# A change to a kernel

A Trainium2 kernel in raw Bass. Each change is traced through the code before it is run; then its result is given, and at the end why.

## The inputs

From the reference program:

~~~python
D_MODEL = 1024
BATCH = 1
SEQ = 512
DEPTH = 2
DEC_BATCH = 8
DEC_SEQ = 8
PAST_LEN = 512
PAGE_SIZE = 128
N_MIXERS = 2
N_FOX_LAYERS = (DEPTH + 1) // 2
N_MLSTM_LAYERS = DEPTH // 2
FOX_HEADS = 16
FOX_HEAD_DIM = D_MODEL // FOX_HEADS
FOX_Q_BLOCK = 128
FOX_IN = 3 * D_MODEL + FOX_HEADS
MLSTM_HEADS = 8
MLSTM_DV = D_MODEL // MLSTM_HEADS
MLSTM_DK = MLSTM_DV // 2
MLSTM_CHUNK = 64
MLSTM_IN = 2 * MLSTM_HEADS * MLSTM_DK + 2 * D_MODEL + 2 * MLSTM_HEADS
MOE_GROUPS = 4
MOE_EXPERTS_PER_GROUP = 8
MOE_EXPERTS = MOE_GROUPS * MOE_EXPERTS_PER_GROUP
MOE_TOP_K = 2
MOE_HIDDEN = 256
RMS_EPS = 1e-6
F32 = jnp.float32
kernel_name = 'hybrid_fox_mlstm_hmoe_step'
~~~

The reference program's inputs, by name, type and shape:

~~~text
x_prompt: float32 [1, 512, 1024]
x_sample: float32 [8, 8, 1024]
cache_k: float32 [1, 40, 128, 16, 64]
cache_v: float32 [1, 40, 128, 16, 64]
cache_logf: float32 [1, 40, 128, 16]
page_table: int32 [8, 4]
state_C: float32 [1, 8, 8, 64, 128]
state_n: float32 [1, 8, 8, 64]
state_m: float32 [1, 8, 8]
norm_mix: float32 [2, 1024]
norm_ffn: float32 [2, 1024]
norm_final: float32 [1024]
fox_w_in: float32 [1, 1024, 3088]
fox_b_f: float32 [1, 16]
fox_w_out: float32 [1, 1024, 1024]
mlstm_w_in: float32 [1, 1024, 3088]
mlstm_b_i: float32 [1, 8]
mlstm_b_f: float32 [1, 8]
mlstm_head_norm: float32 [1, 8, 128]
mlstm_w_out: float32 [1, 1024, 1024]
moe_w_group: float32 [2, 1024, 4]
moe_b_group: float32 [2, 4]
moe_w_router: float32 [2, 1024, 32]
moe_b_router: float32 [2, 32]
moe_w_gate: float32 [2, 32, 1024, 256]
moe_w_up: float32 [2, 32, 1024, 256]
moe_w_down: float32 [2, 32, 256, 1024]
~~~

## The kernel

This version passes the check below. Parts that the changes do not touch are left out, as marked.

~~~python
from contextlib import ExitStack
import numpy as np
import concourse.bass as bass
from concourse import mybir
F32 = mybir.dt.float32
I32 = mybir.dt.int32
U32 = mybir.dt.uint32
ALU = mybir.AluOpType
ACT = mybir.ActivationFunctionType
AX = mybir.AxisListType.X
P = 128
D = 1024
KC = D // P
PROMPT, SB, SS = 512, 8, 8
SAMP = SB * SS
NT = PROMPT // P + 1
TOK = PROMPT + SAMP
ROWS = [P] * (NT - 1) + [SAMP]
# ... lines 19 to 24 left out
GROUPS, PER, EXP, HID = 4, 8, 32, 256
LG = GROUPS + EXP
SLOT = 64
GW = 32
GTILES = P // GW
STATIC = EXP // 2
MORE = 18
# ... lines 32 to 36 left out
NOWHERE = 2.0 ** 16
# ... lines 38 to 84 left out
    def __init__(self, eng, sem, base=0):
        self.eng, self.sem, self.base, self.n = eng, sem, base, 0
# ... lines 87 to 94 left out
def trunk(nc, i, o):
    with ExitStack() as ctx:
# ... lines 97 to 101 left out
        def sem(name):
            while len(taken) <= len(phases):
                taken.append([])
            taken[len(phases)].append(name)
            return sets[len(phases) % 2][len(taken[len(phases)]) - 1]
        def sb(name, shape, dt=F32, where=ctx):
            return where.enter_context(nc.sbuf_tensor(name, shape, dt))
        ps = ctx.enter_context(nc.psum_tensor("ps", [P, 8, 512], F32))
        psf = ps[:].rearrange("p b n -> p (b n)")
# ... lines 111 to 113 left out
        x_dram = nc.dram_tensor("x_rows", (TOK, D), F32, kind="Internal").ap()
# ... lines 115 to 125 left out
        half = sb("half", [P, 1])
# ... lines 127 to 136 left out
        back_in = [[lasting(f"back_in{layer}_{n}") for n in range(NT)] for layer in range(2)]
# ... lines 138 to 140 left out
        gl_in, last_gain = lasting("gl_in"), []
        BEGUN = ((0, 1), (0, 2))
        def project_tile(pe, layer, w, n, chunks):
            for c in chunks:
                pe.wait_ge(out_in[c], 16 * (layer + 1))
# ... lines 146 to 148 left out
        def idle_products(pe, count, bank):
            for _ in range(count):
                pe.matmul(ps[:, bank, :], ident, const("ones")[:, 0:512], start=True, stop=True)
# ... lines 152 to 191 left out
        def fox_project(pages, arena, qT, kT, v, tri):
# ... lines 193 to 279 left out
            def load_gain(eng, layer, k, landed):
                g = i["norm_ffn" if k else "norm_mix"]
                eng.dma_start(gains[:, 2 * layer + k, :], g[layer, :].rearrange("(p c) -> p c", c=KC)).then_inc(landed, 16)
# ... lines 283 to 285 left out
            def sp_(sp):
                for n in ORDER:
                    src = i["x_prompt"][0, n * P:(n + 1) * P, :] if n < L else i["x_sample"].rearrange("b s d -> (b s) d")
                    sp.dma_start(x[0:ROWS[n], n, :], src).then_inc(x_in[n], 16)
                sp.wait_ge(zeroed, 3)
                sp.dma_start(wf[:, :, 0:FH], w_view[:, :, 3 * D:3 * D + FH]).then_inc(wf_in, 16)
# ... lines 292 to 544 left out
            def unit_sum(dve, unit, k):
# ... lines 546 to 550 left out
                for dst, cols in places(unit, u, m):
                    ins = dve.scalar_tensor_tensor(dst, ps[:, bank, cols], scale_of(unit), src[:, cols], ALU.mult, ALU.add)
# ... lines 553 to 558 left out
            def act_(act):
# ... lines 560 to 564 left out
                for n in ORDER:
                    r = ROWS[n]
# ... lines 567 to 578 left out
            def dve_(dve):
# ... lines 580 to 583 left out
                def mean(at):
                    n = ORDER[at]
                    dve.wait_ge(squared, at + 1)
                    dve.tensor_scalar(ms[:, n:n + 1], sq[:, n:n + 1], 1.0 / D, EPS, ALU.mult, ALU.add).then_inc(meaned, 1)
                def scale(at):
                    n = ORDER[at]
                    r = ROWS[n]
                    dve.wait_ge(rooted, at + 1)
                    dve.tensor_scalar(rows[0:r, n, :], x[0:r, n, :], rstd[0:r, n:n + 1], None, ALU.mult).then_inc(scaled, 1)
                def keep(at):
                    n = ORDER[at]
                    r = ROWS[n]
# ... lines 596 to 655 left out
                def keep_keys(n):
                    r = ROWS[n]
# ... lines 658 to 675 left out
            phases.append(dict(sp=sp_, pool=pool_, pe=pe_, act=act_, dve=dve_))
# ... lines 677 to 679 left out
        def fox_attention(part, qT, kT, v, pages, w0):
# ... lines 681 to 695 left out
            kpg = [part("kpg").rearrange("p (g n) -> p g n", g=NPAGE), x[:, 0:NPAGE, :],
                   part("qT", NPAGE * D).rearrange("p (g n) -> p g n", g=NPAGE)]
            vpg = [t.rearrange("p (g n) -> p g n", g=NPAGE)
                   for t in (part("vpg"), part("kT", NPAGE * D), part("sc", NPAGE * D))]
            RING = len(kpg)
# ... lines 701 to 717 left out
            k_in, v_in = [sem(f"dk_in{u}") for u in range(RING)], [lasting(f"dv_in{u}") for u in range(RING)]
# ... lines 719 to 726 left out
            def sp_(sp):
# ... lines 728 to 746 left out
                def keys_in(b):
                    for g in range(NPAGE):
                        load_page(sp, i["cache_k"], kpg[b % RING], pages, b, g, k_in[b % RING])
# ... lines 750 to 772 left out
            def pool_(pool):
# ... lines 774 to 785 left out
                for h in range(2):
                    r = slice(h * FD, (h + 1) * FD)
# ... lines 788 to 793 left out
                for u in range(2):
                    r = slice(32 * u, 32 * u + FH)
# ... lines 796 to 799 left out
                def values_in(b):
                    for g in range(NPAGE):
                        load_page(pool, i["cache_v"], vpg[b % RING], pages, b, g, v_in[b % RING])
# ... lines 803 to 820 left out
            def scores(pe, s):
# ... lines 822 to 824 left out
                for h in range(2):
                    r = slice(h * FD, (h + 1) * FD)
# ... lines 827 to 856 left out
            def d_turn_keys(pe, b, pairs):
                for p in pairs:
# ... lines 859 to 861 left out
                    for g in range(NPAGE):
                        mm = pe.transpose(ps[:, p % 4, g * P:(g + 1) * P], kpg[b % RING][:, g, p * P:(p + 1) * P], ident)
# ... lines 864 to 873 left out
            def d_values(pe, b):
                pe.wait_ge(dt_kept, b + 1)
                pe.wait_ge(dts_kept, b + 1)
                pe.wait_ge(v_in[b % RING], 64 * (b // RING + 1))
                if b:
                    pe.wait_ge(do_kept, b)
                for k in range(NPAGE + 1):
                    for g in range(4):
                        src = vpg[b % RING][:, k, :] if k < NPAGE else v[:, NT - 1, :]
# ... lines 883 to 911 left out
            def pe_(pe):
                scores(pe, 0)
                for s in range(STEPS + 2):
# ... lines 915 to 924 left out
                    elif s >= 5:
# ... lines 926 to 933 left out
                    elif s:
                        turn_weights(pe, s - 1)
                for b in range(SB + 1):
                    if 0 < b < SB:
                        pe.wait_ge(k_in[b % RING], 64 * (b // RING + 1))
# ... lines 939 to 951 left out
                    elif b == SB:
# ... lines 953 to 956 left out
            def keep_turned(eng, s, h):
                p, t = divmod(s, QT_)
                eng.wait_ge(t_done, 2 * s + h + 1)
                if p:
                    eng.wait_ge(pv_done, QT_ * (p - 1) + t + 1)
                dst = pT[:, h, 0:t + 1, t * P:(t + 1) * P]
                src = ps[:, 4 + h, 0:(t + 1) * P].rearrange("p (k q) -> p k q", q=P)
                if h:
                    eng.tensor_copy(dst, src).then_inc(t_kept[1], 1)
                else:
                    eng.activation(dst, src, ACT.Copy).then_inc(t_kept[0], 1)
            def act_(act):
# ... lines 969 to 980 left out
                for s in range(STEPS + 3):
                    if 2 <= s < STEPS + 2:
                        keep_turned(act, s - 2, 0)
# ... lines 984 to 1018 left out
            def dve_(dve):
# ... lines 1020 to 1039 left out
                for s in range(STEPS + 3):
                    if s >= 9 and s % QT_ == 1:
                        output((s - 9) // QT_)
                    if 2 <= s < STEPS + 2:
                        keep_turned(dve, s - 2, 1)
# ... lines 1045 to 1051 left out
                def d_keep_keys(b, p):
# ... lines 1053 to 1055 left out
                    elif p == 1:
                        dve.wait_ge(pv_done, QT_ * PAIRS)
                    dve.tensor_copy(KT_[:, p, :], ps[:, p % 4, :]).then_inc(kt_kept[1], 1)
                def d_maximum(b):
# ... lines 1060 to 1063 left out
                    dve.tensor_tensor_reduce(pr[:, b % 2, :], psf[:, 4 * 512:4 * 512 + W], dbias, -1.0, -NEG,
# ... lines 1065 to 1079 left out
                def d_place(b):
                    dve.wait_ge(dot_done, b + 1)
                    for h in range(2):
                        r = slice(h * FD, (h + 1) * FD)
# ... lines 1084 to 1106 left out
            phases.append(dict(sp=sp_, pool=pool_, pe=pe_, act=act_, dve=dve_))
            pa.close()
        def out_and_experts(layer, w):
            tag = f"moe{layer}_"
            mx = ExitStack()
            gain = gains[:, 2 * layer + 1, :]
# ... lines 1113 to 1118 stand in the diff
            spare = turned[:].rearrange("p c t -> p (c t)")
            xg, y = (spare[:, k * D:(k + 2) * D].rearrange("p (s d) -> p s d", s=2) for k in (0, 2))
            sg, hid = spare[:, 4 * D:4 * D + HID], spare[:, 4 * D + HID:4 * D + 2 * HID]
            wr = sb(tag + "wr", [P, KC, SLOT], where=mx)
            lb = sb(tag + "lb", [P, 1], where=mx)
            lT = sb(tag + "lT", [P, NT * P], where=mx)
            oh = lT[:, 0:2 * NT * EXP].rearrange("p (j n e) -> p j n e", j=2, n=NT)
            et = lT[0:1, 0:MORE * EXP].rearrange("p (m e) -> p m e", e=EXP)
# ... lines 1127 to 1131 left out
            c32 = {n: wr[:].rearrange("p c s -> p (c s)")[:, 256 + k * EXP:256 + (k + 1) * EXP] for k, n in enumerate(("ov", "end", "far"))}
            rowsel = sb(tag + "rowsel", [P, 2 * NT, SLOT], where=mx)
            scratch = rowsel[:].rearrange("p k s -> p (k s)")
            picked = scratch[:, 0:2 * NT * EXP].rearrange("p (j n e) -> p j n e", j=2, n=NT)
            mine = scratch[:, 2 * NT * EXP:3 * NT * EXP].rearrange("p (n g k) -> p n g k", n=NT, g=GROUPS)
            e8 = {n: scratch[:, (3 * EXP + k * PER) * NT:(3 * EXP + (k + 1) * PER) * NT].rearrange("p (n k) -> p n k", k=PER)
                  for k, n in enumerate(("en", "ea", "both8"))}
            aT = [scratch[:, k * 2 * P:(k + 1) * 2 * P].rearrange("p (m t) -> p m t", t=P) for k in range(2)]
            tilesel = sb(tag + "tilesel", [P, 2 * NT, 2, EXP], where=mx)
            more_sel = tilesel[:, :, :, 0:MORE]
            more_hit = wr[:].rearrange("p c s -> p (c s)")[:, 0:2 * NT * MORE].rearrange("p (k t) -> p k t", t=MORE)
            row = sb(tag + "row", [P, 2, STATIC], U32, where=mx)
# ... lines 1144 to 1150 stand in the diff
            squared, meaned, rooted = sem(tag + "squared"), sem(tag + "meaned"), sem(tag + "rooted")
            scaled, flipped, gained, kept = sem(tag + "scaled"), sem(tag + "flipped"), sem(tag + "gained"), sem(tag + "kept")
            cleared_, wr_in, lg_done, lT_kept, lg_turned = (sem(tag + "cleared"), sem(tag + "wr_in"), sem(tag + "lg_done"),
                                                            sem(tag + "lT_kept"), sem(tag + "lg_turned"))
            own, to_exp, exped = sem(tag + "own"), sem(tag + "to_exp"), sem(tag + "exped")
# ... lines 1156 to 1162 stand in the diff
            a_ready, at_done, at_kept, y_done = sem(tag + "a_ready"), sem(tag + "at_done"), sem(tag + "at_kept"), sem(tag + "y_done")
            y_kept_a, y_kept_v = sem(tag + "y_kept_a"), sem(tag + "y_kept_v")
            FINE = (SLOTS, STATIC - 1)
            fine_in = {p: [sem(tag + f"fine_in{p}_{u}") for u in range(2)] for p in FINE}
            gu_half = sem(tag + "gu_half")
            more_w, more_x = sem(tag + "more_w"), lasting(tag + "more_x")
            more_out = lasting(tag + "more_out")
# ... lines 1170 to 1192 stand in the diff
                                 i["moe_w_down"][layer, 2 * p + half].rearrange("(p c) n -> p c n", c=2)).then_inc(down_in[p % SLOTS], 16)
# ... lines 1194 to 1199 stand in the diff
                sp.dma_start(wr[:, :, GROUPS:LG], i["moe_w_router"][layer].rearrange("(p c) n -> p c n", c=KC)).then_inc(wr_in, 16)
# ... lines 1201 to 1231 stand in the diff
                        with sp.If(live > 2 * q):
                            sp.wait_ge(y_done, STATIC + q)
                            for half in range(2):
                                e = sp.value_load(ctl[0:1, 2 * q + half:2 * q + half + 1], min_val=0, max_val=EXP - 1)
                                for k, name in enumerate(("moe_w_gate", "moe_w_up")):
                                    sp.dma_start(gu[0][:, half, k], i[name][layer, bass.ds(e, 1)].rearrange("a (p c) n -> p (a c) n", c=KC)
                                                 ).then_inc(more_w, 16)
                                sp.dma_start(wd[0][:, half], i["moe_w_down"][layer, bass.ds(e, 1)].rearrange("a (p c) n -> p (a c) n", c=2)
                                             ).then_inc(more_w, 16)
            def late_(sp):
                sp.wait_ge(scattered, 1)
                for n in range(NT) if layer else (0, 1, L, 2, 3):
                    sp.dma_start(held[n][0:ROWS[n], :], y_dram[2 * n * P:2 * (n * P + ROWS[n]), :].rearrange("(p j) d -> p (j d)", j=2)
                                 ).then_inc(back_in[layer][n], 16)
            def rows_of(k, p):
                return row[:, k, p:p + 1] if p < STATIC else more_row[:, k, p - STATIC:p - STATIC + 1]
            def gather(pool, p, s, landed):
                pool.indirect_dma_start(xg[:, s, :], None, h_dram[layer], bass.IndirectOffsetOnAxis(ap=rows_of(0, p), axis=0),
# ... lines 1250 to 1255 left out
            def pool_(pool):
                pool.memset(wr[:], 0.0).then_inc(cleared_, 1)
                pool.memset(lb[:], 0.0).then_inc(cleared_, 1)
# ... lines 1259 to 1262 left out
                pool.wait_ge(index_ready, 1)
                for p in range(2):
                    gather(pool, p, p, x_in[p])
                for p in range(STATIC):
                    if p + 2 < STATIC:
# ... lines 1268 to 1272 left out
                scatter(pool, STATIC - 1, (STATIC - 1) % 2, y_out[(STATIC - 1) % 2])
                for s in range(2):
                    pool.wait_ge(y_out[s], 16 * (STATIC // 2))
                with pool.If(live > 0):
                    for q in range(MORE // 2):
                        with pool.If(live > 2 * q):
                            pool.wait_ge(xt_done, STATIC + q)
                            gather(pool, STATIC + q, 0, more_x)
                            scatter(pool, STATIC + q, 0, more_out)
                            pool.wait_ge(more_out, 16 * q + 16)
                pool.sem_inc(scattered, 1)
            def multiply_out(pe):
                for c in range(KC):
                    pe.wait_ge(out_in[c], 16 * (layer + 1))
                    for n in range(L):
                        if n in BEGUN[layer] and c < KC // 2:
# ... lines 1289 to 1294 left out
                pe.wait_ge(added, 1)
# ... lines 1296 to 1300 left out
            def flip(pe, n):
                r = ROWS[n]
                pe.wait_ge(scaled, n + 1)
                if n < 2:
                    pe.wait_ge(added, n + 2)
                elif n < L:
                    pe.wait_ge(gained, n - 1)
                else:
                    pe.wait_ge(added, L + 2)
                for c in range(KC):
                    mm = pe.transpose(ps2[:, (1, 2, 1, 2, 0)[n], c * P:c * P + r], rows[0:r, n, c:D:KC], ident[0:r, 0:r])
                mm.then_inc(flipped, 1)
            def logits(pe, n):
                r = ROWS[n]
                pe.wait_ge(gained, n + 1)
                for c in range(KC):
                    half = c % 2
                    mm = pe.matmul(psf[half * SLOT:(half + 1) * SLOT, 6 * 512 + n * P:6 * 512 + n * P + r], wr[:, c, :],
# ... lines 1319 to 1326 stand in the diff
                pe.wait_ge(both_ready, 2)
                pe.matmul(ps[:, 1, 0:(NT + 1) * EXP], const("before"), both[:].rearrange("p n e -> p (n e)"), start=True, stop=False)
                for j, r in enumerate(ROWS):
# ... lines 1330 to 1333 left out
                for k in range(2 * NT):
                    for h in range(2):
                        mm = pe.matmul(ps[h * SLOT:(h + 1) * SLOT, 2, 0:2 * STATIC].rearrange("s (u t) -> s u t", u=2), rowsel[:, k, :],
# ... lines 1337 to 1346 stand in the diff
                for c in range(KC):
                    mm = pe.transpose(psf[:, c * P:(c + 1) * P], xg[:, s, c:D:KC], ident)
                mm.then_inc(xt_done, 1)
            def gate_up(pe, p, s):
                for c in range(KC):
                    if p < STATIC:
# ... lines 1353 to 1359 stand in the diff
                mm.then_inc(gu_done, 1)
            def turn_hidden(pe, p):
                for m in range(2):
                    mm = pe.transpose(ps[:, 4, m * P:(m + 1) * P], hid[:, m:HID:2], ident)
                mm.then_inc(at_done, 1)
            def down(pe, p, s):
                for n in range(2):
                    for m in range(2):
                        for half in range(2):
                            h = slice(half * SLOT, (half + 1) * SLOT)
# ... lines 1370 to 1372 left out
            def pe_(pe):
# ... lines 1374 to 1377 left out
                pe.wait_ge(added, L)
# ... lines 1379 to 1383 left out
                flip(pe, 4)
                logits(pe, 3)
                logits(pe, 4)
# ... lines 1387 to 1396 stand in the diff
                        pe.wait_ge(a_ready, p - 1)
                    gate_up(pe, p, s)
                    if p + 1 < STATIC:
                        pe.wait_ge(x_in[(p + 1) % 2], 16 * ((p + 1) // 2 + 1))
                        turn_rows(pe, p + 1, (p + 1) % 2)
                    if p == STATIC - 1:
# ... lines 1403 to 1405 left out
                    if p:
                        pe.wait_ge(at_kept, p)
                        pe.wait_ge(down_in[(p - 1) % SLOTS], 32 * ((p - 1) // SLOTS + 1))
# ... lines 1409 to 1411 left out
                        down(pe, p - 1, (p - 1) % SLOTS)
                    if p < STATIC - 1:
# ... lines 1414 to 1416 left out
                pe.wait_ge(at_kept, STATIC)
                pe.wait_ge(down_in[(STATIC - 1) % SLOTS], 32 * ((STATIC - 1) // SLOTS + 1))
                pe.wait_ge(y_kept_a, STATIC - 1)
                pe.wait_ge(y_kept_v, STATIC - 1)
                down(pe, STATIC - 1, (STATIC - 1) % SLOTS)
                with pe.If(live > 0):
                    for q in range(MORE // 2):
                        p = STATIC + q
# ... lines 1425 to 1436 left out
            def square(act, n):
                r = ROWS[n]
                act.wait_ge(added, n + 1 if n < L else L + 2)
                act.activation(rows[0:r, n, :], x[0:r, n, :], ACT.Square, accum_out=sq[0:r, n:n + 1]).then_inc(squared, 1)
            def scale(act, n):
                r = ROWS[n]
                act.wait_ge(rooted, n + 1)
                act.activation(rows[0:r, n, :], x[0:r, n, :], ACT.Copy, scale=rstd[0:r, n:n + 1]).then_inc(scaled, 1)
            def silu_gate(act, p):
                act.wait_ge(gu_done, p + 1)
# ... lines 1447 to 1453 left out
            def act_(act):
# ... lines 1455 to 1465 left out
                for p in range(STATIC + 1):
                    if p < STATIC:
# ... lines 1468 to 1475 left out
                with act.If(live > 0):
                    for q in range(MORE // 2):
                        p = STATIC + q
                        with act.If(live > 2 * q):
                            silu_gate(act, p)
                            keep_hidden(act, p)
                            act.wait_ge(y_out[0], 16 * (STATIC // 2))
# ... lines 1483 to 1485 left out
            def mean(dve, n):
                dve.wait_ge(squared, n + 1)
                dve.tensor_scalar(ms[:, n:n + 1], sq[:, n:n + 1], 1.0 / D, EPS, ALU.mult, ALU.add).then_inc(meaned, 1)
            def keep_gained(dve, n):
                r = ROWS[n]
# ... lines 1491 to 1494 left out
            def add_tile(dve, n):
                dve.wait_ge(multiplied, n + 1)
                dve.tensor_tensor(x[:, n, :], x[:, n, :], ps2[:, n, :], ALU.add).then_inc(added, 1)
            def add_samples(dve):
                dve.wait_ge(multiplied, NT)
                for half in range(2):
                    cols = slice(half * 512, half * 512 + 512)
                    dve.tensor_tensor(x[0:SAMP, L, cols], x[0:SAMP, L, cols], ps[half * SAMP:(half + 1) * SAMP, half, :], ALU.add
                                      ).then_inc(added, 1)
            def routes(dve):
# ... lines 1505 to 1513 left out
                def floor_slots(out, val, less):
                    ch(dve.tensor_scalar(out, val, 1.0 / SLOT, -(SLOT / 2 - 0.5 + less) / SLOT, ALU.mult, ALU.add))
                    ch(dve.tensor_scalar(out, out, ROUND, ROUND, ALU.add, ALU.subtract))
                def of_group(ap):
# ... lines 1518 to 1525 stand in the diff
                goh = g4["goh"][:]
                first_max(goh, g, s5["gmax"][:], s5["gtop"][:], g4["ga"][:], const("rev4"), GROUPS)
                ch(dve.tensor_tensor(mine, of_group(goh), ex, ALU.mult))
# ... lines 1529 to 1542 left out
                hot = lT[:, 0:2 * NT * EXP].rearrange("p (k e) -> p k e", e=EXP)
# ... lines 1544 to 1555 left out
                numbers = const("iota_slot").unsqueeze(1).broadcast_to([P, 2 * NT, SLOT])
                rank = s10["r"][:].rearrange("p j n -> p (j n)").unsqueeze(2)
                dve.tensor_tensor(rowsel[:], numbers, rank.broadcast_to([P, 2 * NT, SLOT]), ALU.is_equal).then_inc(sel_ready, 1)
# ... lines 1559 to 1564 left out
                dve.tensor_scalar(row[:].rearrange("s u t -> s (u t)"), ps[:, 2, 0:2 * STATIC], NOWHERE, None, ALU.add).then_inc(index_ready, 1)
# ... lines 1566 to 1568 left out
                ch.step(dve.scalar_tensor_tensor(s10["md"][:], s10["fl"][:], -float(SLOT), s10["r"][:], ALU.mult, ALU.add))
# ... lines 1570 to 1574 left out
                ch.step(dve.tensor_tensor(rowsel[:], numbers, md.broadcast_to([P, 2 * NT, SLOT]), ALU.is_equal))
                ch(dve.tensor_tensor(more_hit, const("iota_tile")[:, EXP:].unsqueeze(1).broadcast_to([P, 2 * NT, MORE]),
                                     tl.broadcast_to([P, 2 * NT, MORE]), ALU.is_equal))
                ch.step(dve.tensor_tensor(more_sel[:, :, 0, :].rearrange("p (j n) e -> p j n e", j=2),
# ... lines 1579 to 1584 stand in the diff
                ch(dve.tensor_copy(ef[:, MORE:], c32["end"][0:1, EXP - 1:EXP]))
                ch(dve.tensor_scalar(ef[:, 0:MORE], ef[:, 0:MORE], float(EXP - 1), None, ALU.min))
                dve.tensor_copy(ctl[:], ef[:]).then_inc(index_ready, 1)
                dve.wait_ge(exped, 2)
                ch.step(dve.tensor_reduce(s5["pg"][:], g4["gb"][:], AX, ALU.add))
                ch(dve.tensor_scalar(s5["den"][:], s5["ex"][:], 1.0, None, ALU.add))
                ch(dve.tensor_tensor(s5["den"][:], s5["den"][:], s5["pg"][:], ALU.mult))
# ... lines 1592 to 1598 stand in the diff
                                  gain.unsqueeze(2).broadcast_to([P, KC, P]), ALU.mult).then_inc(xt_kept, 1)
            def times_up(dve, p):
                dve.wait_ge(silu_done, p + 1)
                dve.tensor_tensor(hid[:], sg[:], ps[:, 2 + p % 2, HID:2 * HID], ALU.mult).then_inc(a_ready, 1)
# ... lines 1603 to 1605 left out
            def dve_(dve):
                dve.memset(lT[:, TOK:], 0.0).then_inc(lT_kept, 1)
                dve.memset(both[:, NT, :], 0.0).then_inc(both_ready, 1)
                dve.wait_ge(x_again, 16 * NT * (layer + 1))
# ... lines 1610 to 1613 left out
                mean(dve, L - 1)
                add_samples(dve)
                keep_gained(dve, 0)
                mean(dve, L)
# ... lines 1618 to 1624 stand in the diff
                    if p + 1 < STATIC:
                        keep_turned(dve, p + 1)
                    if p:
                        s = (p - 1) % 2
# ... lines 1629 to 1632 left out
                with dve.If(live > 0):
                    for q in range(MORE // 2):
                        p = STATIC + q
                        with dve.If(live > 2 * q):
                            keep_turned(dve, p)
                            times_up(dve, p)
                            dve.wait_ge(y_out[0], 16 * (STATIC // 2))
# ... lines 1640 to 1642 left out
            phases.append(dict(sp=sp_, pool=pool_, pe=pe_, act=act_, dve=dve_, clears="act", late=late_))
            mx.close()
        def combine(dve, layer, n, j, combined, at):
            r = ROWS[n]
# ... lines 1647 to 1653 stand in the diff
            L = NT - 1
            HT = TOK // 2
            hnorm = sb("hnorm", [P, D], where=small)
# ... lines 1657 to 1669 left out
            R = slice(0, SAMP)
# ... lines 1671 to 1717 left out
            GATES = 2 * MH * MK + 2 * D
# ... lines 1719 to 1722 left out
            def sp_(sp):
                sp.dma_start(wg[:, :, 0:2 * MH], w_view[:, :, GATES:GATES + 2 * MH]).then_inc(wg_in, 16)
                load_block(sp, 0)
                for at, n in enumerate(ORDER):
                    sp.wait_ge(combined, 2 * (at + 1))
                    sp.dma_start(x_dram[n * P:n * P + ROWS[n], :], x[0:ROWS[n], n, :]).then_inc(x_out, 16)
                load_block(sp, 1)
                load_block(sp, 2)
                sp.dma_start(hnorm[:], i["mlstm_head_norm"].rearrange("a h v -> a (h v)").broadcast_to([P, D])
# ... lines 1732 to 1756 left out
            def pool_(pool):
# ... lines 1758 to 1792 left out
                for n, r in enumerate(ROWS):
# ... lines 1794 to 1802 left out
            def pieces(block):
                return [slice(0, KH)] if block.shape[2] == P else [slice(c, c + 1) for c in range(KH)]
# ... lines 1805 to 1829 left out
            def turn_keys(pe, n):
                r = ROWS[n]
# ... lines 1832 to 1836 left out
            def turn_gates(pe):
                pe.wait_ge(exped, 1)
                pe.wait_ge(kn_kept, NT)
                for n, r in enumerate(ROWS):
                    for k, src in enumerate((a, enm, wk)):
# ... lines 1842 to 1850 left out
            def sample_scores(pe):
                pe.wait_ge(nat_kept, 3)
                pe.wait_ge(qs_ready, 1)
                for h in range(MH):
                    r = slice((h % 2) * MK, (h % 2 + 1) * MK)
# ... lines 1856 to 1883 left out
            def wide_product(pe, pair, k):
# ... lines 1885 to 1896 left out
                for j in range(2):
# ... lines 1898 to 1900 left out
                    elif k == 6:
                        pe.wait_ge(w_summed, 6 * pair + 2 + j + 1)
                    elif pair and k == 0:
                        pe.wait_ge(w_copied, 6 + j + 1)
                    elif pair and k == 1:
                        pe.wait_ge(w_summed, j + 1)
                    elif k == 5:
# ... lines 1908 to 1931 left out
            def fold_gates(pe):
                pe.wait_ge(g_kept, 1)
                for half in range(2):
                    for at, own_columns in ((0, slice(MH, 2 * MH)), (32, slice(0, MH))):
# ... lines 1936 to 1944 left out
            def flip(pe, n):
                at, r = ORDER.index(n), ROWS[n]
# ... lines 1947 to 1949 left out
                for c in range(KC):
                    mm = pe.transpose(ps2[:, at % 2, c * P:c * P + r], rows[0:r, n, c:D:KC], ident[0:r, 0:r])
                mm.then_inc(flipped, 1)
            def pe_(pe):
                idle_products(pe, 7, 5)
                for n in ORDER[0:3]:
                    flip(pe, n)
                    idle_products(pe, 1, 5)
# ... lines 1958 to 1993 left out
            def narrow_places(unit, u, m):
                out, g = (kT, 2 + m) if unit == 0 else (qT, 2 * (unit - 1) + m)
                return [(out[:, g, u * HP:(u + 1) * HP], slice(0, HP)),
                        (out[:, g, PROMPT + u * HS:PROMPT + (u + 1) * HS], slice(HP, HT))]
# ... lines 1998 to 2005 left out
            def act_(act):
                for at, n in enumerate(ORDER):
                    r = ROWS[n]
# ... lines 2009 to 2022 left out
                for unit in range(UNITS):
                    x_bank, y_bank, _ = BANKS[unit]
                    for k, bank in enumerate((x_bank, y_bank, x_bank)):
# ... lines 2026 to 2030 left out
                    for dst, cols in narrow_places(unit, 1, 0):
                        ins = act.activation(dst, ps[:, x_bank, cols], ACT.Copy, scale=narrow_scale(unit))
# ... lines 2033 to 2040 left out
                for k, (hf, m) in enumerate(((0, 0), (1, 1), (0, 1))):
# ... lines 2042 to 2044 left out
                for n, r in enumerate(ROWS):
# ... lines 2046 to 2050 left out
                for k, (hf, m) in enumerate(((0, 0), (1, 1), (0, 1))):
# ... lines 2052 to 2061 left out
                for k, (hf, m) in enumerate(((0, 1), (1, 1), (0, 0))):
# ... lines 2063 to 2068 left out
            def scale(act, at):
                n = ORDER[at]
                r = ROWS[n]
                act.wait_ge(rooted, at + 1)
                act.activation(rows[0:r, n, :], x[0:r, n, :], ACT.Copy, scale=rstd[0:r, n:n + 1]).then_inc(scaled, 1)
            def dve_(dve):
                ch = Chain(dve, own)
                dve.memset(wg[:, :, 2 * MH:GW], 0.0).then_inc(wg_zero, 1)
                def mean(at):
                    n = ORDER[at]
                    dve.wait_ge(squared, at + 1)
                    dve.tensor_scalar(ms[:, n:n + 1], sq[:, n:n + 1], 1.0 / D, EPS, ALU.mult, ALU.add).then_inc(meaned, 1)
                def keep(at):
                    n = ORDER[at]
                    r = ROWS[n]
# ... lines 2084 to 2128 left out
                def unit_sums(unit):
                    x_bank, y_bank, z_bank = BANKS[unit]
                    for k, ((u, m), bank, kept) in enumerate((((0, 1), y_bank, 2), ((1, 1), x_bank, 1), ((0, 0), z_bank, 0))):
                        dve.wait_ge(product, 7 * unit + 4 + k)
                        dve.wait_ge(copied, 4 * unit + kept + 1)
                        for dst, cols in narrow_places(unit, u, m):
                            ins = dve.scalar_tensor_tensor(dst, ps[:, bank, cols], narrow_scale(unit), part_sums[:, kept, cols], ALU.mult, ALU.add)
# ... lines 2136 to 2139 left out
                for b in range(SB):
                    t = slice(PROMPT + b * SS, PROMPT + (b + 1) * SS)
# ... lines 2142 to 2145 left out
                for b in range(SB):
                    t = slice(PROMPT + b * SS, PROMPT + (b + 1) * SS)
# ... lines 2148 to 2203 left out
                for k, (hf, mb) in enumerate(((0, 1), (1, 1), (0, 0), (1, 0))):
# ... lines 2205 to 2208 left out
            phases.append(dict(sp=sp_, pool=pool_, pe=pe_, act=act_, dve=dve_, clears="act"))
# ... lines 2210 to 2240 left out
        def mlstm_cells(qT, kT, knat, vaug, og, nat, carryb, C, qs, ws, tri01, negg_dram, zone, w1):
# ... lines 2242 to 2279 left out
            def sp_(sp):
# ... lines 2281 to 2283 left out
                for n in range(NT):
                    sp.dma_start(x[0:ROWS[n], n, :], x_dram[n * P:n * P + ROWS[n], :]).then_inc(x_again, 16)
# ... lines 2286 to 2310 left out
                pool.tensor_scalar(kwm[:, b % 2, :], knat[R, L, :], const("same", SAMP)[:, b:b + 1], None, ALU.mult
                                   ).then_inc(kwm_ready, 1)
# ... lines 2313 to 2621 left out
        def finish():
# ... lines 2623 to 2629 left out
            def sp_(sp):
                for n in range(NT):
                    sp.wait_ge(ended, n + 1)
                    to = o["y_prompt"][0, n * P:(n + 1) * P, :] if n < L else o["y_sample"].rearrange("b s d -> (b s) d")
                    sp.dma_start(to, rows[0:ROWS[n], n, :]).then_inc(y_out, 16)
# ... lines 2635 to 2643 left out
            def mean(dve, n):
                dve.wait_ge(squared, n + 1)
                dve.tensor_scalar(ms[:, n:n + 1], sq[:, n:n + 1], 1.0 / D, EPS, ALU.mult, ALU.add).then_inc(meaned, 1)
# ... lines 2647 to 2716 left out
~~~

## The check

Each version is built for the chip and then run in the instruction-level simulator with its race detector on. The run must end, and the outputs must be finite and agree with the reference within bounds. A version can fail by a data race, a semaphore race, a deadlock, NaN or inf, wrong values, a read of memory that it has not written, or a refusal by the build. The simulator fills memory that was never written with NaN and refuses most reads of bytes that still belong to an earlier tile.

## Change 1, to the kernel above

~~~diff
--- before.py
+++ after.py
@@ -1113,6 +1113,9 @@
             L = NT - 1
             SLOTS = 3
             gu = {s: sb(tag + f"gu{s}", [P, 2, 2, KC, HID], where=mx) for s in ((2, 0, 1) if layer else (0, 1, 2))}
+            RING = 2 * SLOTS + 1
+            units = [gu[u // 2][:, u % 2] for u in range(2 * SLOTS)]
+            units.append(x[:, 0:4, :].rearrange("p n d -> p (n d)").rearrange("p (k c n) -> p k c n", k=2, c=KC))
             wd = [sb(tag + f"wd{s}", [P, 2, 2, D], where=mx) for s in range(SLOTS - 1)]
             wd.append(rows[:, 0:4, :].rearrange("p (h m) d -> p h m d", h=2))
             xT = rows[:, L, :].rearrange("p (c t) -> p c t", t=P)
@@ -1144,7 +1147,7 @@
             more_row = sb(tag + "more_row", [P, 2, MORE // 2], U32, where=mx)
             held = [gu[n // 4][:].rearrange("p h k c n -> p (h k c n)")[:, n % 4 * 2 * D:(n % 4 + 1) * 2 * D] for n in range(NT)]
             back.append(held)
-            last_gain.append(gu[1][:].rearrange("p h k c n -> p (h k c n)")[:, 2 * D:3 * D])
+            last_gain.append(gu[2][:].rearrange("p h k c n -> p (h k c n)")[:, 2 * D:3 * D])
             ef = sb(tag + "ef", [1, MORE + 1], where=mx)
             ctl = sb(tag + "ctl", [1, MORE + 1], I32, where=mx)
             multiplied, added = sem(tag + "multiplied"), sem(tag + "added")
@@ -1156,7 +1159,8 @@
             both_ready, rank_done, sel_ready, src_done = sem(tag + "both"), sem(tag + "rank"), sem(tag + "sel"), sem(tag + "src")
             index_ready, more_ready, more_done = sem(tag + "index"), sem(tag + "more_ready"), sem(tag + "more_done")
             scattered = lasting(tag + "scattered")
-            gu_in, down_in = [sem(tag + f"gu_in{s}") for s in range(SLOTS)], [sem(tag + f"down_in{s}") for s in range(SLOTS)]
+            x_kept = sem(tag + "x_kept")
+            gu_in, down_in = [sem(tag + f"gu_in{s}") for s in range(SLOTS + 1)], [sem(tag + f"down_in{s}") for s in range(SLOTS)]
             x_in = [lasting(tag + f"x_in{u}") for u in range(2)]
             y_out = [lasting(tag + f"y_out{u}") for u in range(2)]
             xt_done, xt_kept, gu_done, silu_done = sem(tag + "xt_done"), sem(tag + "xt_kept"), sem(tag + "gu_done"), sem(tag + "silu")
@@ -1170,23 +1174,26 @@
             def used(eng):
                 eng.wait_ge(index_ready, 3)
                 return eng.value_load(ctl[0:1, MORE:MORE + 1], min_val=0, max_val=MORE)
-            def load_gate_up(sp, p):
-                for half in range(2):
-                    for k, name in enumerate(("moe_w_gate", "moe_w_up")):
-                        sp.dma_start(gu[p % SLOTS][:, half, k],
-                                     i[name][layer, 2 * p + half].rearrange("(p c) n -> p c n", c=KC)).then_inc(gu_in[p % SLOTS], 16)
-            def load_gate_up_part(sp, p, u):
+            def place(p, half):
+                return units[(2 * p + half) % RING]
+            def freed_by(p, half):
+                return (2 * p + half - RING) // 2 + 1
+            def load_half(sp, p, half):
+                for k, name in enumerate(("moe_w_gate", "moe_w_up")):
+                    sp.dma_start(place(p, half)[:, k], i[name][layer, 2 * p + half].rearrange("(p c) n -> p c n", c=KC)
+                                 ).then_inc(gu_in[p % (SLOTS + 1)], 16)
+            def load_half_part(sp, p, half, u):
                 cs = slice(u * KC // 2, (u + 1) * KC // 2)
-                for half in range(2):
-                    for k, name in enumerate(("moe_w_gate", "moe_w_up")):
-                        sp.dma_start(gu[p % SLOTS][:, half, k, cs, :],
-                                     i[name][layer, 2 * p + half].rearrange("(p c) n -> p c n", c=KC)[:, cs, :]).then_inc(fine_in[p][u], 16)
+                for k, name in enumerate(("moe_w_gate", "moe_w_up")):
+                    sp.dma_start(place(p, half)[:, k, cs, :], i[name][layer, 2 * p + half].rearrange("(p c) n -> p c n", c=KC)[:, cs, :]
+                                 ).then_inc(fine_in[p][u], 16)
+            def whole_halves(p):
+                return {SLOTS: 1, STATIC - 1: 0}.get(p, 2)
             def wait_gate_up(pe, p, c):
-                if p in FINE:
-                    if c % (KC // 2) == 0:
-                        pe.wait_ge(fine_in[p][2 * c // KC], 64)
-                elif c == 0:
-                    pe.wait_ge(gu_in[p % SLOTS], 64 * sum(q not in FINE for q in range(p % SLOTS, p + 1, SLOTS)))
+                if c == 0 and whole_halves(p):
+                    pe.wait_ge(gu_in[p % (SLOTS + 1)], 32 * sum(whole_halves(q) for q in range(p % (SLOTS + 1), p + 1, SLOTS + 1)))
+                if p in FINE and c % (KC // 2) == 0:
+                    pe.wait_ge(fine_in[p][2 * c // KC], 32 * (2 - whole_halves(p)))
             def load_down(sp, p):
                 for half in range(2):
                     sp.dma_start(wd[p % SLOTS][:, half],
@@ -1194,6 +1201,9 @@
             def keep_row_tile(sp, n):
                 sp.wait_ge(scaled, n + 1)
                 sp.dma_start(h_dram[layer][n * P:n * P + ROWS[n], :], rows[0:ROWS[n], n, :]).then_inc(kept, 16)
+            def keep_x(sp, n):
+                sp.wait_ge(added, n + 1 if n < L else L + 2)
+                sp.dma_start(x_dram[n * P:n * P + ROWS[n], :], x[0:ROWS[n], n, :]).then_inc(x_kept, 16)
             def sp_(sp):
                 sp.wait_ge(cleared_, 2)
                 sp.dma_start(wr[:, :, 0:GROUPS], i["moe_w_group"][layer].rearrange("(p c) n -> p c n", c=KC)).then_inc(wr_in, 16)
@@ -1201,31 +1211,48 @@
                 sp.dma_start(lb[0:GROUPS, :], i["moe_b_group"][layer:layer + 1, :].rearrange("a n -> n a"), allow_slow_non_contiguous=True).then_inc(wr_in, 16)
                 sp.dma_start(lb[GROUPS:LG, :], i["moe_b_router"][layer:layer + 1, :].rearrange("a n -> n a"), allow_slow_non_contiguous=True).then_inc(wr_in, 16)
                 for p in range(2):
-                    load_gate_up(sp, p)
+                    for half in range(2):
+                        load_half(sp, p, half)
                     load_down(sp, p)
                 for n in range(L - 1):
                     keep_row_tile(sp, n)
+                    keep_x(sp, n)
                 sp.wait_ge(multiplied, NT)
-                load_gate_up(sp, 2)
+                for half in range(2):
+                    load_half(sp, 2, half)
                 keep_row_tile(sp, L - 1)
                 keep_row_tile(sp, L)
+                keep_x(sp, L - 1)
+                keep_x(sp, L)
                 sp.wait_ge(flipped, NT)
                 sp.wait_ge(kept, 16 * NT)
                 load_down(sp, 2)
+                sp.wait_ge(x_kept, 16 * NT)
+                load_half(sp, SLOTS, 0)
                 for p in range(SLOTS, STATIC + 1):
-                    if p in FINE:
+                    if p == SLOTS:
+                        sp.wait_ge(gu_half, 1)
+                        load_half_part(sp, p, 1, 0)
+                        sp.wait_ge(gu_done, 1)
+                        load_half_part(sp, p, 1, 1)
+                    elif p == STATIC - 1:
+                        sp.wait_ge(gu_done, freed_by(p, 1))
                         for u in range(2):
-                            sp.wait_ge(gu_half if p == SLOTS and u == 0 else gu_done, p - SLOTS + 1)
-                            load_gate_up_part(sp, p, u)
+                            for half in range(2):
+                                load_half_part(sp, p, half, u)
                     elif p < STATIC:
-                        sp.wait_ge(gu_done, p - SLOTS + 1)
-                        load_gate_up(sp, p)
+                        for half in range(2):
+                            sp.wait_ge(gu_done, freed_by(p, half))
+                            load_half(sp, p, half)
                     if p > SLOTS:
                         sp.wait_ge(y_done, p - SLOTS)
                         load_down(sp, p - 1)
                 if layer == 1:
                     sp.wait_ge(gu_done, STATIC - 1)
                     sp.dma_start(last_gain[1], i["norm_final"].rearrange("(a d) -> a d", a=1).broadcast_to([P, D])).then_inc(gl_in, 16)
+                sp.wait_ge(gu_done, STATIC - 2)
+                for n in (0, 1, L, 2, 3):
+                    sp.dma_start(x[0:ROWS[n], n, :], x_dram[n * P:n * P + ROWS[n], :]).then_inc(back_in[layer][n], 16)
                 live = used(sp)
                 with sp.If(live > 0):
                     for q in range(MORE // 2):
@@ -1319,8 +1346,8 @@
                                    turned[:, c, n * P:n * P + r], start=(c < 2), stop=(c >= KC - 2))
                 mm.then_inc(lg_done, 1)
             def route(pe):
-                pe.wait_ge(lT_kept, 2)
                 for n in range(NT):
+                    pe.wait_ge(lT_kept, 2 if n < L else 3)
                     mm = pe.matmul(ps[:, 0, n * LG:(n + 1) * LG], lT[:, n * P:(n + 1) * P], const("fold"), start=True, stop=True)
                 mm.then_inc(lg_turned, 1)
                 idle_products(pe, 5, 4)
@@ -1337,10 +1364,11 @@
                                        tilesel[:, k, :, h:EXP:2], start=(k == 0), stop=(k == 2 * NT - 1))
                 mm.then_inc(src_done, 1)
                 idle_products(pe, 2, 4)
+            def route_more(pe):
                 pe.wait_ge(more_ready, 1)
                 for k in range(2 * NT):
                     for h in range(2):
-                        mm = pe.matmul(ps[h * SLOT:(h + 1) * SLOT, 3, 0:MORE].rearrange("s (u t) -> s u t", u=2), rowsel[:, k, :],
+                        mm = pe.matmul(ps[h * SLOT:(h + 1) * SLOT, 7, 0:MORE].rearrange("s (u t) -> s u t", u=2), rowsel[:, k, :],
                                        more_sel[:, k, :, h:MORE:2], start=(k == 0), stop=(k == 2 * NT - 1))
                 mm.then_inc(more_done, 1)
             def turn_rows(pe, p, s):
@@ -1353,7 +1381,7 @@
                         wait_gate_up(pe, p, c)
                     for half in range(2):
                         h = slice(half * SLOT, (half + 1) * SLOT)
-                        mm = pe.matmul(ps[h, 2 + p % 2, :].rearrange("s (k f) -> s k f", k=2), xT[:, c, h], gu[s][:, half, :, c, :],
+                        mm = pe.matmul(ps[h, 2 + p % 2, :].rearrange("s (k f) -> s k f", k=2), xT[:, c, h], (place(p, half) if p < STATIC else gu[0][:, half])[:, :, c, :],
                                        start=(c == 0), stop=(c == KC - 1))
                     if p == 0 and c == KC // 2 - 1:
                         mm.then_inc(gu_half, 1)
@@ -1387,10 +1415,11 @@
                 route(pe)
                 pe.wait_ge(x_in[0], 16)
                 turn_rows(pe, 0, 0)
-                idle_products(pe, 1, 4)
+                route_more(pe)
                 for p in range(STATIC):
                     s = p % SLOTS
                     if p == STATIC - 2:
+                        pe.wait_ge(index_ready, 3)
                         idle_products(pe, 2, 7)
                     pe.wait_ge(xt_kept, p + 1)
                     if p >= 2:
@@ -1518,8 +1547,9 @@
                     return ap.unsqueeze(3).broadcast_to([P, NT, GROUPS, PER])
                 def in_group(ap):
                     return ap.unsqueeze(2).broadcast_to([P, NT, GROUPS, PER])
-                dve.wait_ge(lg_done, NT)
-                dve.tensor_scalar(lT[:, 0:TOK], psf[:, 6 * 512:6 * 512 + TOK], lb[:, 0:1], None, ALU.add).then_inc(lT_kept, 1)
+                for n, cols in ((L, slice(0, PROMPT)), (NT, slice(PROMPT, TOK))):
+                    dve.wait_ge(lg_done, n)
+                    dve.tensor_scalar(lT[:, cols], psf[:, 6 * 512 + cols.start:6 * 512 + cols.stop], lb[:, 0:1], None, ALU.add).then_inc(lT_kept, 1)
                 dve.wait_ge(lg_turned, 1)
                 lg = ps[:, 0, 0:NT * LG].rearrange("p (n e) -> p n e", e=LG)
                 g, ex = lg[:, :, 0:GROUPS], lg[:, :, GROUPS:].rearrange("p n (g k) -> p n g k", k=PER)
@@ -1579,6 +1609,7 @@
                                           more_hit.rearrange("p (j n) t -> p j n t", j=2), token.broadcast_to([P, 2, NT, MORE]), ALU.mult))
                 ch(dve.tensor_tensor(more_sel[:, :, 1, :], more_hit, back_row.broadcast_to([P, 2 * NT, MORE]), ALU.mult))
                 dve.sem_inc(more_ready, 1)
+                keep_turned(dve, 0)
                 ch(dve.tensor_tensor(et, c32["end"][0:1, :].unsqueeze(1).broadcast_to([1, MORE, EXP]),
                                      const("iota_tile", 1)[:, 0:MORE].unsqueeze(2).broadcast_to([1, MORE, EXP]), ALU.is_le))
                 ch.step(dve.tensor_reduce(ef[:, 0:MORE], et, AX, ALU.add))
@@ -1592,7 +1623,7 @@
                 ch(dve.reciprocal(share[0][:], s5["den"][:]))
                 ch(dve.tensor_tensor(share[1][:], share[0][:], s5["ex"][:], ALU.mult))
                 dve.wait_ge(more_done, 1)
-                dve.tensor_scalar(more_row[:].rearrange("s u t -> s (u t)"), ps[:, 3, 0:MORE], NOWHERE, None, ALU.add).then_inc(index_ready, 1)
+                dve.tensor_scalar(more_row[:].rearrange("s u t -> s (u t)"), ps[:, 7, 0:MORE], NOWHERE, None, ALU.add).then_inc(index_ready, 1)
             def keep_turned(dve, p):
                 dve.wait_ge(xt_done, p + 1)
                 dve.tensor_tensor(xT[:], psf[:, 0:KC * P].rearrange("p (c t) -> p c t", t=P),
@@ -1618,7 +1649,6 @@
                 for n in range(1, NT):
                     keep_gained(dve, n)
                 routes(dve)
-                keep_turned(dve, 0)
                 for p in range(STATIC + 1):
                     if p < STATIC:
                         times_up(dve, p)
@@ -1647,7 +1677,7 @@
             if j:
                 dve.wait_ge(combined, 2 * at + 1)
             else:
-                dve.wait_ge(back_in[layer][n], 16)
+                dve.wait_ge(back_in[layer][n], 32)
             dve.scalar_tensor_tensor(x[0:r, n, :], back[layer][n][0:r, j * D:(j + 1) * D], share[j][0:r, n:n + 1], x[0:r, n, :], ALU.mult, ALU.add
                                      ).then_inc(combined, 1)
         def mlstm_project(qT, kT, knat, vaug, og, nat, carryb, C, qs, ws, tri01, negg_dram, small, zone):
~~~

### Trace

1. Hunks in order.
 - `RING` = 7 and `units`: six gate/up halves in `gu`, a seventh over `x[:, 0:4, :]`.
 - `last_gain` moves from `gu[1]` to `gu[2]`.
 - `x_kept` is new; `gu_in` grows to four.
 - `place`, `freed_by`, `load_half`, `load_half_part`, `whole_halves` and `wait_gate_up` replace the slot scheme.
 - `keep_x` saves x to `x_dram`; SP's list is rewritten and reloads x on `back_in`.
 - `route` splits the `lT_kept` wait; `route_more` moves behind `turn_rows(pe, 0, 0)` and from bank 3 to bank 7.
 - `gate_up` reads `place`; PE gains an `index_ready` wait.
 - DVE copies the logits in two parts, calls `keep_turned(dve, 0)` inside `routes`, and reads bank 7.
 - `combine` waits for 32.

2. Shapes. `gu[u // 2][:, u % 2]` is [P, 2, 8, 256], 4096 floats per partition. `x[:, 0:4, :]` is 4 x 1024 = 4096, split as k=2, c=8, n=256. `[:, :, c, :]` is [P, 2, 256], as the old operand was. The seventh half takes no new SBUF.

3. Ring by hand.
 - p=0,1,2 fill units 0 to 5.
 - p=3 half 0 is index 6, in x; half 1 is index 7, unit 0.
 - p=4 takes units 1 and 2: `freed_by` gives 1 and 2, and their old readers are p=0 and p=1.
 - p=7 takes indices 14 and 15, units 0 and 1, freed by 4 and 5; old readers are p=3 half 1 and p=4 half 0. That matches.
 - p=15 takes indices 30 and 31, units 2 and 3. Its wait is `freed_by(p, 1)` = 24//2+1 = 13, covering old readers p=11 half 1 and p=12 half 0.
 `gu_done` rises on the last matmul of each p. The Trainium skill's TensorE page says matmuls complete in program order, so the count is sound.

4. Could p=3 half 1 overwrite unit 0 too soon? Part 0 waits `gu_half` 1, raised at p=0, c=3, half=1, after chunks 0 to 3 are read; part 1 waits `gu_done` 1. Closed.

5. Load counts. Each `load_half` adds 32 to `gu_in[p % 4]`. The waits are p=0: 64; p=3: 32; p=4: 128; p=7: 32*(1+2) = 96; p=11: 160; p=15: none. Fine parts: p=3 gets two DMAs per part, wait 32; p=15 gets four, wait 64. Could p+4's increments satisfy p's wait? Half 0 of p+4 waits `gu_done` (2p+1)//2+1 = p+1, which is after p's matmuls and so after its wait. Each wait equals the full total, as the DMA page demands.

6. Is x free at `load_half(sp, SLOTS, 0)`? Writers of x: `add_tile` and `add_samples`, which follow DVE's `x_again` wait on the loads into x. Readers: ACT's `square` and `scale`, and the new save. SP first waits `kept` 80, and each of those DMAs follows `scaled`, hence squaring and scaling. It then waits `x_kept` 80, all five saves landed. `keep_x` waits `added` n+1, or L+2 = 6 for the samples, whose two halves each increment. Closed.

7. Reload. Indices in x are 6, 13, 20 and 27; 27 is p=13 half 1. `sp.wait_ge(gu_done, STATIC - 2)` is 14, so p=13 has been multiplied. The reload adds 16 to `back_in[layer][n]`, `late_` adds another 16, and `combine` waits 32, the sum of both. `x_dram` rows were saved before. In layer 0 the next writer of `x_dram` waits `combined`, which follows the reload. In layer 1 the saves wait `added`, which follows DVE's `x_again` wait on the reads of `x_dram`.

8. Does SP stall anyone? At p it waits `gu_done` p-2 and `y_done` p-3 before `load_down(p-1)`. PE does `gate_up(p-1)` and `down(p-2)` without that load. At p=16 it waits `y_done` 13, then `gu_done` 15 and 14, which PE reaches with loads already issued. No cycle.

9. `last_gain`: the old place lay in unit 2, now used by p=15, while the load waits only for `gu_done` 15. The new one is columns 2048 to 3071 of `gu[2]`, unit 4, last used by index 25, p=12. The later static steps and the extra loads into `gu[0]` avoid it. `held` takes `gu[0]` and the first 2048 columns of `gu[1]`. Whether `finish` allocates over `gu[2]` lies in left-out lines.

10. Logits. `lg_done` 4 releases bank 6, tiles 0 to 3, while PE may write tile 4 at 6*512+512, bank 7. These are different banks. `lT_kept` is 1 from the memset, 2 for columns 0 to 511, 3 for 512 to 575. Tile 4 reads columns 512 to 639 and waits 3. Closed.

11. `turn_rows(0)` now writes banks 0 and 1 before `more_ready`. Does DVE still read those banks? Its wait on `x_in[0]` needs a gather, and the gather needs `index_ready` 1, so every earlier DVE read is past. The printed routing reads after it are of SBUF, or of bank 7 for `more_row`; `keep_turned(dve, 0)` reads banks 0 and 1 itself, behind `xt_done` 1. Some lines there are left out. Closed on what is printed.

12. Bank 7. `route_more` follows the bank-7 logits read through `lT_kept` 3. DVE reads it after `more_done` and raises `index_ready` to 3. The idle products into bank 7 at p=14 now wait for that 3. Bank 3, written by `gate_up(1)`, no longer holds the extra index products. `rowsel` becomes `aT` only after `times_up(0)`, which follows all of `routes`.

13. `keep_turned(0)` inside `routes` waits `xt_done` 1. PE issues `turn_rows(0)` before `route_more`, so it does not depend on anything later in DVE's list. DVE then waits `more_done`, which needs only `more_ready`, already raised. `xT` is row tile L of `rows`; its flip precedes in PE order, and the gather reads rows that `kept` saved, though the pool's wait for it is left out. `gate_up(0)` may start earlier: bank 2's index read precedes `index_ready` 1. ACT's first silu writes `sg` in `turned`, which the printed routing does not use. No cycle.

14. Semaphores. Two more names per expert phase; the size of `sets` is left out. No printed line shows it exceeded.

15. Weighing. No fault follows from a printed line. The riskiest new access is the weight load over x, closed by `sp.wait_ge(x_kept, 16 * NT)` with the `kept` wait before it, and on return by `back_in` at 32. Residual risk sits in left-out lines: DVE reads of banks 0 and 1 after the first index, allocations in `finish`, and the semaphore supply. The forecast is a pass.

Verdict before the run: it passes the check (chance of passing: 77 in 100).

### Result

The version passed the check. It also gave the right result on a Trainium2 chip.

## Why change 1 passed

A near version failed with a data race:

~~~text
RaceCondition: Single-core race (core 0)
WRITE(moe1_gu1) without proper synchronization with prior op WRITE(moe1_gu1) that updates set1_44 to 32, but this WRITE only waited on set1_44 >= 0 since its last clear or decrement (8 increments before that are not counted). Both are SDMA packets (numbered per (queue, engine) ring, over the whole run, in the order their producers registered them): prior is packets on HWDGE queue of SP (qSPDynamicHW) engines 0,1,2,3,4,5,6,7,8,9,10,11,12,13,14,15 (#428 on engine 0); current is packets on HWDGE queue of SP (qSPDynamicHW) engines 0,1,2,3,4,5,6,7,8,9,10,11,12,13,14,15 (#439 on engine 0): same ring [cut]
[cut]
~~~

From that version to this one:

~~~diff
--- before.py
+++ after.py
@@ -1148,5 +1148,5 @@
             held = [gu[n // 4][:].rearrange("p h k c n -> p (h k c n)")[:, n % 4 * 2 * D:(n % 4 + 1) * 2 * D] for n in range(NT)]
             back.append(held)
-            last_gain.append(gu[1][:].rearrange("p h k c n -> p (h k c n)")[:, 2 * D:3 * D])
+            last_gain.append(gu[2][:].rearrange("p h k c n -> p (h k c n)")[:, 2 * D:3 * D])
             ef = sb(tag + "ef", [1, MORE + 1], where=mx)
             ctl = sb(tag + "ctl", [1, MORE + 1], I32, where=mx)
~~~

The place most easily broken is the final-gain load in layer 1. SP sends it after `sp.wait_ge(gu_done, STATIC - 1)`, 15, so p=14 is multiplied but p=15's weights may still be landing.

With `RING` = 7, p=15 takes indices 30 and 31, units 2 and 3, both in `gu[1]`. In the near version `last_gain` was columns 2048 to 3071 of `gu[1]`, inside unit 2. The load with `half` 0, `u` 0, `k` 1 fills exactly those columns, and its 16 brings `fine_in[15][0]` to 32. The message names two SDMA writes of `moe1_gu1`, the prior one raising a semaphore to 32 with no wait on it: likely this pair. In the kernel before the change, slot `p % SLOTS` put p=15 in `gu[0]` and p=13 last in `gu[1]`, so 15 covered it.

`gu[2]` columns 2048 to 3071 are unit 4, last loaded as index 25, p=12 half 1. PE waited for that load and raised `gu_done` to 13 after reading it, so 15 covers write and read. The deciding rule is in the code and message; the DMA page agrees: two writes of the same bytes by DMAs on one queue are unordered without a wait on a completion semaphore.

The trace in hindsight. Step 9 decided it: it placed the old gain area in unit 2, used by p=15 while the wait is 15, and the new one in unit 4, last used by p=12. Recounted and right: waits of 64, 32, 128, 96 and 160 on `gu_in`, 64 on `fine_in` for p=15, 80 on `kept` and `x_kept`, 32 on `back_in`. Steps 9, 11, 13 and 14 left points to unprinted lines: allocations in `finish`, DVE reads of banks 0 and 1, the pool's wait, the size of `sets`. The pass settles these for the check, and the chip run gave the right result. Step 15 ranked the load over x as riskiest; the near run shows the gain area failing, and no run shows the x load failing.

To carry over. When a buffer ring's mapping changes, recompute for every other tenant of those bytes which load last fills them, and check that the tenant's existing wait covers that load's landing.
